# A change to a kernel

A Trainium2 kernel in Tile. Each change is traced through the code before it is run; then its result is given, and at the end why.

## The reference

~~~python
import numpy as np
def setup_inputs():
    batch, seq_len, vocab = 8, 1024, 8192
    logits = np.random.randn(batch, seq_len, vocab).astype(np.float32)
    labels = np.random.randint(0, vocab, (batch, seq_len)).astype(np.int32)
    return {
        "logits": logits,
        "labels": labels,
    }
def reference(logits: np.ndarray, labels: np.ndarray) -> np.ndarray:
    logits_max = np.max(logits, axis=-1, keepdims=True)
    exp_logits = np.exp(logits - logits_max)
    softmax = exp_logits / np.sum(exp_logits, axis=-1, keepdims=True)
    batch, seq_len, vocab = logits.shape
    one_hot = np.zeros_like(logits)
    batch_idx = np.arange(batch)[:, None]
    seq_idx = np.arange(seq_len)[None, :]
    one_hot[batch_idx, seq_idx, labels] = 1.0
    return (softmax - one_hot).astype(np.float32)
import numpy as _np_drawn
_drawn = setup_inputs
def setup_inputs():
    _np_drawn.random.seed(115843249)
    return _drawn()
~~~

## The kernel

This version passes the check below.

~~~python
from contextlib import ExitStack
import concourse.bass as bass
import concourse.tile as tile
from concourse import mybir
from concourse._compat import with_exitstack
P = 128
G = 2
SLOTS = 3
LOADS = "sssrrwwwwwwwwwwwwwwwwwwwwwwwwrrr"
STORES = "rrwwwwwwwwwwwwwwwwwwwwwwwrrrrrrr"
ORDER = "rrbbbbbbbbbbbbbbbbbbbbbbbrrrrrrr"
@with_exitstack
def kernel_body(
    ctx: ExitStack,
    tc: tile.TileContext,
    logits: bass.AP,
    labels: bass.AP,
    out: bass.AP,
):
    nc = tc.nc
    fp32 = mybir.dt.float32
    i32 = mybir.dt.int32
    i16 = mybir.dt.int16
    u8 = mybir.dt.uint8
    bf16 = mybir.dt.bfloat16
    Act = mybir.ActivationFunctionType
    Alu = mybir.AluOpType
    x_nv = logits.flatten_outer_dims()
    o_nv = out.flatten_outer_dims()
    N, V = x_nv.shape
    T = N // P
    B = T // G
    W = V // 4
    lab_bp = labels.rearrange("a b -> (a b)").rearrange("(b q) -> b q", q=G * P)
    x_b = x_nv.rearrange("(b p j) v -> b p j v", p=P, j=G)
    o_b = o_nv.rearrange("(b p j) v -> b p j v", p=P, j=G)
    const = ctx.enter_context(tc.tile_pool(name="const", bufs=1))
    psum = ctx.enter_context(tc.tile_pool(name="psum", bufs=1, space=bass.MemoryType.PSUM))
    X = const.tile([P, SLOTS, G, V], fp32)
    lab_raw = const.tile([B, G * P], labels.dtype)
    lab_f = const.tile([B, G, P], fp32)
    ident = const.tile([B, B], fp32)
    lab = const.tile([P, G, B], i32)
    part = const.tile([P, G, B], i32)
    word = const.tile([P, G, B], fp32)
    unit = const.tile([P, G, B], fp32)
    minus = const.tile([P, G, B], fp32)
    count16 = const.tile([P, W], i16)
    away = const.tile([P, W], bf16)
    m, s, r = (const.tile([P, T], fp32, name=n) for n in ("m", "s", "r"))
    hot = psum.tile([P, G, W], i32)
    lab_ps = hot[:, 0, :].bitcast(fp32)[:, :T].rearrange("p (j b) -> p j b", j=G)
    with tc.tile_critical():
        sem = tc.alloc_semaphore
        got = [[sem(f"got{i}{q}") for q in range(4)] for i in range(SLOTS)]
        put = [[sem(f"put{i}{q}") for q in range(4)] for i in range(SLOTS)]
        lab_got, dve, act, pe, pool = (sem(n) for n in ("lab_got", "dve", "act", "pe", "pool"))
        count = {}
        def run(engine, waits, counter, method, **operands):
            waits = list(dict.fromkeys(waits))
            for w in waits[:-1]:
                engine.wait_ge(*w)
            instruction = getattr(engine, method)(**operands)
            for w in waits[-1:]:
                instruction._wait_ge(*w)
            step = 16 if method == "dma_start" else 1
            instruction.then_inc(counter, step)
            count[counter.name] = count.get(counter.name, 0) + step
            return counter, count[counter.name]
        every, rows = slice(0, P), slice(0, G)
        one = [slice(j, j + 1) for j in range(G)]
        halves = [slice(i, P, 2) for i in range(2)]
        quarters = [slice(i, P, 4) for i in range(4)]
        PIECES = {
            "r": [(every, js) for js in one],
            "s": [(ps, js) for js in one for ps in halves],
            "w": [(every, rows)],
            "h": [(ps, rows) for ps in halves],
            "q": [(ps, rows) for ps in quarters],
        }
        def meets(a, b):
            sets = [[set(range(*d.indices(n))) for d, n in zip(p, (P, G))] for p in (a, b)]
            return all(x & y for x, y in zip(*sets))
        loaded, stored = {}, {}
        maxed, summed, marked, finished, freed = {}, {}, {}, {}, {}
        def load(b):
            loaded[b] = []
            before = stored.get(b - SLOTS, [])
            for q, piece in enumerate(PIECES[LOADS[b]]):
                ps, js = piece
                free = [w for other, w in before if meets(piece, other)]
                queue = nc.scalar if LOADS[b] == "s" and ps == halves[1] else nc.sync
                w = run(
                    queue, free, got[b % SLOTS][q], "dma_start",
                    out=X[ps, b % SLOTS, js, :], in_=x_b[b, ps, js, :],
                )
                loaded[b].append((piece, w))
        def store(t):
            b, j = divmod(t, G)
            stored.setdefault(b, [])
            for q, piece in enumerate(PIECES[STORES[b]]):
                ps, js = piece
                if js.stop != j + 1:
                    continue
                w = run(
                    nc.scalar, [finished[t]], put[b % SLOTS][q], "dma_start",
                    out=o_b[b, ps, js, :], in_=X[ps, b % SLOTS, js, :],
                )
                stored[b].append((piece, w))
        def row(t):
            return X[:, t // G % SLOTS, t % G, :]
        def at(tile_, t):
            return tile_[:, t % G, t // G : t // G + 1]
        def row_max(t):
            b, j = divmod(t, G)
            arrived = {w[0].name: w for piece, w in loaded[b] if meets(piece, (every, one[j]))}
            maxed[t] = run(
                nc.vector, arrived.values(), dve, "tensor_reduce",
                out=m[:, t : t + 1], in_=row(t), axis=mybir.AxisListType.X, op=Alu.max, negate=True,
            )
        def exponentials(t):
            w = run(
                nc.scalar, [maxed[t]], act, "activation",
                out=row(t), in_=row(t), func=Act.Exp, bias=m[:, t : t + 1], scale=1.0,
                accum_out=s[:, t : t + 1],
            )
            summed[t] = w
        def mark(t):
            if t >= T:
                return
            w = run(
                nc.scalar, ([made] if t < G else [freed[t - G]]) + ([marked[t - 1]] if t else []), act, "activation",
                out=away[:], in_=count16[:], func=Act.Abs, bias=at(word, t), scale=1.0,
            )
            marked[t] = run(
                nc.scalar, [w], act, "activation",
                out=hot[:, t % G, :], in_=away[:], func=Act.Relu, bias=at(unit, t), scale=at(minus, t),
            )
        def finish(t, n=1):
            w = run(nc.vector, [summed[t]], dve, "reciprocal", out=r[:, t : t + 1], in_=s[:, t : t + 1])
            bytes_ = hot[:, t % G, :].bitcast(u8)
            for i in range(n):
                c = slice(i * V // n, (i + 1) * V // n)
                last = run(
                    nc.vector, [marked[t], w] if i == 0 else [], dve, "scalar_tensor_tensor",
                    out=row(t)[:, c], in0=row(t)[:, c], scalar=r[:, t : t + 1], in1=bytes_[:, c],
                    op0=Alu.mult, op1=Alu.subtract,
                )
            finished[t] = freed[t] = last
        w_raw = run(nc.scalar, [], lab_got, "dma_start", out=lab_raw[:], in_=lab_bp)
        for b in range(SLOTS):
            load(b)
        w = run(nc.gpsimd, [], pool, "memset", ap=ident[:], constant=0.0)
        w_ident = run(
            nc.gpsimd, [w], pool, "affine_select",
            out=ident[:], in_=ident[:], compare_op=Alu.not_equal, fill=1.0,
            base=0, pattern=[[-1, B]], channel_multiplier=1,
        )
        w_made = run(
            nc.gpsimd, [], pool, "iota", out=count16[:], pattern=[[1, W]], base=0, channel_multiplier=0
        )
        step = mybir.dt.size(labels.dtype) // 4
        lab32 = lab_raw[:].bitcast(i32).rearrange("b (p j s) -> b j p s", j=G, s=step)
        w_lab = run(nc.vector, [w_raw], dve, "tensor_copy", out=lab_f[:], in_=lab32[:, :, :, 0])
        for j in range(G):
            w = run(
                nc.tensor, [w_ident, w_lab], pe, "transpose",
                out=lab_ps[:, j, :], in_=lab_f[:, j, :], identity=ident[:],
            )
        w = run(nc.vector, [w], dve, "tensor_copy", out=lab[:], in_=lab_ps)
        w = run(
            nc.vector, [w], dve, "tensor_scalar",
            out=part[:], in0=lab[:], scalar1=2, scalar2=None, op0=Alu.arith_shift_right,
        )
        w_word = run(
            nc.vector, [w], dve, "tensor_scalar",
            out=word[:], in0=part[:], scalar1=-1.0, scalar2=None, op0=Alu.mult,
        )
        w = run(
            nc.vector, [w_word], dve, "tensor_scalar",
            out=lab[:], in0=lab[:], scalar1=3, scalar2=None, op0=Alu.bitwise_and,
        )
        w = run(
            nc.vector, [w], dve, "tensor_copy", out=minus[:], in_=lab[:]
        )
        powers = [256.0**k for k in range(4)]
        w = run(
            nc.vector, [w], dve, "tensor_scalar",
            out=unit[:], in0=minus[:], scalar1=0.0, scalar2=powers[0], op0=Alu.is_equal, op1=Alu.mult,
        )
        for k in (1, 2, 3):
            w = run(
                nc.vector, [w], dve, "tensor_scalar",
                out=part[:].bitcast(fp32), in0=minus[:], scalar1=float(k),
                scalar2=powers[k], op0=Alu.is_equal, op1=Alu.mult,
            )
            w = run(
                nc.vector, [w], dve, "tensor_tensor",
                out=unit[:], in0=unit[:], in1=part[:].bitcast(fp32), op=Alu.add,
            )
        made_dve = run(
            nc.vector, [w], dve, "tensor_scalar",
            out=minus[:], in0=unit[:], scalar1=-1.0, scalar2=None, op0=Alu.mult,
        )
        nc.scalar.wait_ge(*w_made)
        made = made_dve
        row_max(0)
        exponentials(0)
        mark(0)
        mark(1)
        for b in range(B):
            t0, t1 = b * G, b * G + 1
            nxt = t1 + 1
            if ORDER[b] == "b":
                if t0 not in maxed:
                    row_max(t0)
                    exponentials(t0)
                row_max(t1)
                exponentials(t1)
                finish(t0)
                store(t0)
                mark(t0 + G)
                finish(t1)
                store(t1)
                mark(t1 + G)
                if b + SLOTS < B:
                    load(b + SLOTS)
                continue
            if t0 not in maxed:
                row_max(t0)
                exponentials(t0)
            row_max(t1)
            finish(t0)
            exponentials(t1)
            store(t0)
            mark(t0 + G)
            ahead = nxt < T and ORDER[b + 1] == "r"
            if ahead:
                row_max(nxt)
            finish(t1, 1 if t1 + 1 < T else 2)
            if ahead:
                exponentials(nxt)
            store(t1)
            mark(t1 + G)
            if b + SLOTS < B:
                load(b + SLOTS)
        for b in range(B - SLOTS, B):
            for _, w in stored[b]:
                nc.scalar.wait_ge(*w)
_INS = ['logits', 'labels']
_OUTS = [((8, 1024, 8192), 'float32')]
def kernel(**inputs):
    import numpy as _np
    import concourse.bacc as _bacc
    import concourse.tile as _tile
    from concourse import mybir as _mybir
    from concourse.bass_utils import run_bass_kernel_spmd as _run
    nc = _bacc.Bacc("TRN2", target_bir_lowering=False, num_devices=1)
    arrays, args = {}, []
    for name in _INS:
        a = _np.ascontiguousarray(inputs[name])
        if a.dtype.kind in "iu":
            a = a.astype(_np.int64)
        arrays[f"in_{name}_dram"] = a
        args.append(nc.dram_tensor(f"in_{name}_dram", a.shape, _mybir.dt.from_np(a.dtype), kind="ExternalInput").ap())
    for i, (shape, dtype) in enumerate(_OUTS):
        dt = _mybir.dt.from_np(_np.dtype(dtype))
        args.append(nc.dram_tensor(f"out_{i}_dram", shape, dt, kind="ExternalOutput").ap())
    with _tile.TileContext(nc) as tc:
        kernel_body(tc, *args)
    r = _run(nc, [arrays], core_ids=[0])
    got = tuple(r.results[0][f"out_{i}_dram"] for i in range(len(_OUTS)))
    return got[0]
~~~

## The check

Each version is built for the chip and then run in the instruction-level simulator with its race detector on. The run must end, and the outputs must be finite and agree with the reference within bounds. A version can fail by a data race, a semaphore race, a deadlock, NaN or inf, wrong values, a read of memory that it has not written, or a refusal by the build. The simulator fills memory that was never written with NaN and refuses most reads of bytes that still belong to an earlier tile. Tile gives a tile its slot at its first write; tiles of one tag take their slots in the order in which the code first writes them, while other ready work may be reordered; a deadlock over slots is found when the kernel is built.

## Change 1, to the kernel above

~~~diff
--- before.py
+++ after.py
@@ -30,7 +30,9 @@
     N, V = x_nv.shape
     T = N // P
     B = T // G
-    W = V // 4
+    C = 1664
+    D = V - C
+    W = D // 4
     lab_bp = labels.rearrange("a b -> (a b)").rearrange("(b q) -> b q", q=G * P)
     x_b = x_nv.rearrange("(b p j) v -> b p j v", p=P, j=G)
     o_b = o_nv.rearrange("(b p j) v -> b p j v", p=P, j=G)
@@ -45,7 +47,9 @@
     word = const.tile([P, G, B], fp32)
     unit = const.tile([P, G, B], fp32)
     minus = const.tile([P, G, B], fp32)
-    count16 = const.tile([P, W], i16)
+    count16 = const.tile([P, max(C, W)], i16)
+    flag = const.tile([P, C], bf16)
+    tail = const.tile([P, G, B], fp32)
     away = const.tile([P, W], bf16)
     m, s, r = (const.tile([P, T], fp32, name=n) for n in ("m", "s", "r"))
     hot = psum.tile([P, G, W], i32)
@@ -82,7 +86,7 @@
             sets = [[set(range(*d.indices(n))) for d, n in zip(p, (P, G))] for p in (a, b)]
             return all(x & y for x, y in zip(*sets))
         loaded, stored = {}, {}
-        maxed, summed, marked, finished, freed = {}, {}, {}, {}, {}
+        maxed, summed, inverse, marked, finished, flagged, trimmed, freed = ({} for _ in range(8))
         def load(b):
             loaded[b] = []
             before = stored.get(b - SLOTS, [])
@@ -103,7 +107,7 @@
                 if js.stop != j + 1:
                     continue
                 w = run(
-                    nc.scalar, [finished[t]], put[b % SLOTS][q], "dma_start",
+                    nc.scalar, [finished[t], trimmed[t]], put[b % SLOTS][q], "dma_start",
                     out=o_b[b, ps, js, :], in_=X[ps, b % SLOTS, js, :],
                 )
                 stored[b].append((piece, w))
@@ -130,7 +134,7 @@
                 return
             w = run(
                 nc.scalar, ([made] if t < G else [freed[t - G]]) + ([marked[t - 1]] if t else []), act, "activation",
-                out=away[:], in_=count16[:], func=Act.Abs, bias=at(word, t), scale=1.0,
+                out=away[:], in_=count16[:, :W], func=Act.Abs, bias=at(word, t), scale=1.0,
             )
             marked[t] = run(
                 nc.scalar, [w], act, "activation",
@@ -138,15 +142,33 @@
             )
         def finish(t, n=1):
             w = run(nc.vector, [summed[t]], dve, "reciprocal", out=r[:, t : t + 1], in_=s[:, t : t + 1])
+            inverse[t] = w
             bytes_ = hot[:, t % G, :].bitcast(u8)
             for i in range(n):
-                c = slice(i * V // n, (i + 1) * V // n)
+                c = slice(i * D // n, (i + 1) * D // n)
                 last = run(
                     nc.vector, [marked[t], w] if i == 0 else [], dve, "scalar_tensor_tensor",
                     out=row(t)[:, c], in0=row(t)[:, c], scalar=r[:, t : t + 1], in1=bytes_[:, c],
                     op0=Alu.mult, op1=Alu.subtract,
                 )
             finished[t] = freed[t] = last
+        def scale_tail(t):
+            w = run(
+                nc.scalar, [inverse[t]], act, "activation",
+                out=row(t)[:, D:], in_=row(t)[:, D:], func=Act.Copy, bias=0.0, scale=r[:, t : t + 1],
+            )
+            trimmed[t] = run(
+                nc.gpsimd, [w, flagged[t]], pool, "tensor_tensor",
+                out=row(t)[:, D:], in0=row(t)[:, D:], in1=flag[:], op=Alu.subtract,
+            )
+            flag_tail(t + 1)
+        def flag_tail(t):
+            if t >= T:
+                return
+            flagged[t] = run(
+                nc.gpsimd, [trimmed[t - 1]] if t else [w_made, made], pool, "tensor_scalar",
+                out=flag[:], in0=count16[:, :C], scalar1=at(tail, t), scalar2=None, op0=Alu.is_equal,
+            )
         w_raw = run(nc.scalar, [], lab_got, "dma_start", out=lab_raw[:], in_=lab_bp)
         for b in range(SLOTS):
             load(b)
@@ -157,7 +179,7 @@
             base=0, pattern=[[-1, B]], channel_multiplier=1,
         )
         w_made = run(
-            nc.gpsimd, [], pool, "iota", out=count16[:], pattern=[[1, W]], base=0, channel_multiplier=0
+            nc.gpsimd, [], pool, "iota", out=count16[:], pattern=[[1, max(C, W)]], base=0, channel_multiplier=0
         )
         step = mybir.dt.size(labels.dtype) // 4
         lab32 = lab_raw[:].bitcast(i32).rearrange("b (p j s) -> b j p s", j=G, s=step)
@@ -172,6 +194,10 @@
             nc.vector, [w], dve, "tensor_scalar",
             out=part[:], in0=lab[:], scalar1=2, scalar2=None, op0=Alu.arith_shift_right,
         )
+        w = run(
+            nc.vector, [w], dve, "tensor_scalar",
+            out=tail[:], in0=lab[:], scalar1=-float(D), scalar2=None, op0=Alu.add,
+        )
         w_word = run(
             nc.vector, [w], dve, "tensor_scalar",
             out=word[:], in0=part[:], scalar1=-1.0, scalar2=None, op0=Alu.mult,
@@ -206,6 +232,7 @@
         made = made_dve
         row_max(0)
         exponentials(0)
+        flag_tail(0)
         mark(0)
         mark(1)
         for b in range(B):
@@ -218,9 +245,11 @@
                 row_max(t1)
                 exponentials(t1)
                 finish(t0)
+                scale_tail(t0)
                 store(t0)
+                finish(t1)
+                scale_tail(t1)
                 mark(t0 + G)
-                finish(t1)
                 store(t1)
                 mark(t1 + G)
                 if b + SLOTS < B:
@@ -232,6 +261,7 @@
             row_max(t1)
             finish(t0)
             exponentials(t1)
+            scale_tail(t0)
             store(t0)
             mark(t0 + G)
             ahead = nxt < T and ORDER[b + 1] == "r"
@@ -240,6 +270,7 @@
             finish(t1, 1 if t1 + 1 < T else 2)
             if ahead:
                 exponentials(nxt)
+            scale_tail(t1)
             store(t1)
             mark(t1 + G)
             if b + SLOTS < B:
~~~

### Trace

1. The diff, hunk by hunk.
- Sizes: `C = 1664`, `D = V - C` = 6528, `W = D // 4` = 1632 (was 2048). This resizes `away` and the PSUM tile `hot`.
- Tiles: `count16` becomes [128, 1664] i16; `flag` [128, 1664] bf16 and `tail` [128, 2, 32] fp32 are new.
- Dictionaries `inverse`, `flagged`, `trimmed` are added.
- `store` also waits on `trimmed[t]`.
- `mark` reads `count16[:, :W]`.
- `finish` covers columns 0 to D and records `inverse[t]`.
- `scale_tail` (ScalarE, then GpSimd) and `flag_tail` (GpSimd) cover columns D to V, on counters `act` and `pool`.
- The iota is 1664 wide; a VectorE instruction fills `tail`.
- The main loop places `flag_tail(0)` and the `scale_tail` calls; in the `b` branch `mark(t0 + G)` moves after `finish(t1)`.

2. SBUF space, in bytes per partition. N = 8192, T = 64, B = 32. X is 3·2·8192·4 = 196608. `lab_raw` (int64) is 2048, `lab_f` 1024, `ident` 128, five [2, 32] tiles 1280, `tail` 256, `count16` 3328, `flag` 3328, `away` 3264, and m, s, r 768. The sum is 212032. The Trainium skill's SBUF page gives about 208 KiB usable, 212992. Every size is a multiple of 32, so it fits with less than 1 KiB left.

3. Who writes `tail` before it is read? `out=tail[:], in0=lab[:], scalar1=-float(D)` waits for the `part` instruction, which follows the copy into `lab`. It precedes the `bitwise_and` that overwrites `lab`, and `word` waits on it, so the overwrite follows. `word` also needs `part`: the `dve` counter rises on one engine, so the later value includes it. `flag_tail(0)` waits on `[w_made, made]`; `made` is the last setup instruction on VectorE. `tail` and `count16` are both complete.

4. Values in the tail. For label 8191, `tail` is 1663, the last iota value; for label 6528 it is 0. For a smaller label it is negative and the flag is zero everywhere. In the head, labels at or above 6528 give word index at least 1632, which no counted position matches, so Relu leaves zero. The last `finish` with n = 2 cuts at 3264, inside 6528. The arithmetic holds.

5. Can `flag` be overwritten while in use? `trimmed[t]` waits on `[w, flagged[t]]`; `flag_tail(t + 1)` waits on `trimmed[t]`. For t = 0, 1 and 63 the chain is serial, ending at `if t >= T`. Each GpSimd read is fenced by a semaphore.

6. The row itself. ScalarE's Copy waits on `inverse[t]`, whose reciprocal waited on `summed[t]`, so both `r` and the exponentials are complete. GpSimd waits on that Copy. VectorE writes columns below 6528 and the other two touch columns from 6528 up, so their bytes are disjoint. The store waits on both. All GpSimd operands are SBUF, so the no-PSUM rule is met.

7. Does any new wait form a cycle? In the `b` branch, ScalarE issues Copy(t1), then a store waiting for GpSimd's `trimmed[t1]`. GpSimd needs Copy(t1), issued earlier, and `flagged[t1]`, which needs only earlier trims. VectorE's `finish(t1)` needs `marked[t1]` and `summed[t1]`, both issued before. In the `r` branch `exponentials(t1)` precedes Copy(t0). No cycle appears. Counters `act`, `dve` and `pool` each rise from one engine, so no foreign increment meets a wait.

8. PSUM layout of `hot = psum.tile([P, G, W], i32)`. Before, each j took 2048·4 = 8192 bytes, exactly four banks: j = 0 in banks 0–3, j = 1 in banks 4–7. Now each j takes 6528 bytes. Row j = 0 spans bytes 0–6527 and row j = 1 spans 6528–13055. Bank 3 is bytes 6144–8191. It now holds the last 384 bytes of j = 0 and the first 1664 bytes of j = 1. `lab_ps` remains in bank 0, ordered by the setup chain.

9. Is a ScalarE write of one row ordered against a VectorE read of the other? The mark of t waits on `freed[t - G]` and `marked[t - 1]`; `finish(t)` waits on `marked[t]` and its reciprocal. These protect one parity only. The PSUM page of the Trainium skill says that two engines on one bank and 32-partition quadrant collide, even at disjoint columns, and that VectorE reading against ScalarE writing is among the measured pairs. All four quadrants are used on both sides.

10. First trip. ScalarE issues `exponentials(0)`, `mark(0)`, `mark(1)`. VectorE issues `row_max(1)` and then `finish(0)`, waiting for `summed[0]` and `marked[0]`. The Relu of `mark(1)` writes bytes from 6528 in bank 3; `finish(0)` reads bytes through 6527 in bank 3. No wait on `marked[1]` precedes that read. The long `row_max(1)` may separate them in time, but no semaphore does.

11. Next, b = 0, branch `r`: `mark(2)` needs `freed[0]` and `marked[1]`, and writes row 0. `finish(1)` reads row 1 and waits on `marked[1]`, `summed[1]`. Neither names the other.

12. Middle trip, b = 10, t0 = 20, t1 = 21. Does the moved `mark(t0 + G)` close the gap? ScalarE now reaches `mark(22)` after Copy(21), which waits on `inverse[21]`. That is the reciprocal issued before the large `scalar_tensor_tensor`, not `finished[21]`. Then Abs waits on `freed[20]` and `marked[21]`, both already met. At 0.96 GHz the VectorE instruction over 6528 elements with a PSUM input lasts about 6.8 µs. Copy takes near 1.7 µs and Abs near 1.6 µs, so Relu(22), writing row 0 through bank 3, starts about 3.3 µs into the read of row 1. The two instructions overlap. `store(21)`, which waits on `finished[21]`, stands after `mark(22)` on ScalarE and so does not help.

13. Last trips: for t0 = 62, `mark(64)` returns at once, so the last pair has no new write. The fault lies in the earlier ones.

14. Weighing. Space, values, tail ordering and slot cycles close. What remains is bank 3, split between the two parities by the new 6528-byte stride, with cross-parity accesses from ScalarE and VectorE that no semaphore orders. In the middle trips those instructions overlap. The forecast is a PSUM bank conflict reported as a data race; the doubt is that the bytes themselves are disjoint, so a detector going by bytes alone would let it through.

Verdict before the run: it fails with a data race (chance of passing: 19 in 100).

### Result

The version failed with a data race.

~~~text
PsumBankConflict: PSUM bank conflict (core 0): Activation WRITE(hot_77) and the earlier DVE READ(hot_77) both use PSUM bank 3, partitions 0-31, and nothing orders them: the earlier instruction is DVE instruction #19 and engine Activation is only synchronized with DVE instructions through #16.
Prior Instruction I-132 : DVE TensorScalarPtr wait:S[dve]>=18 out=[dt.float32@X_61_set:[[49152, 128], [1, 6528]]] in=[dt.float32@X_61_set:[[49152, 128], [1, 6528]], dt.float32@r_76_set:[[64, 128], [1, 1]], dt.uint8@hot_77_set:[[13056, 128], [1, 6528]]] op0=AluOpType.mult reverse0=False op1=AluOpType.subtract reverse1=False apply_transpose=False is_tensor_scalar_addr=False is_scalar_tensor_tensor=True is_tensor_tensor_scan=False negate_second_output=False  update:S[dve]++1
Current Instruction I-127 : ACT Activation wait:S[act]>=4 out=[dt.int32@hot_77_set+1632:[[3264, 128], [1, 1632]]] in=[dt.bfloat16@away_73_set:[[1632, 128], [1, 1632]], dt.float32@unit_68_set+32:[[64, 128], [1, 1]], dt.float32@minus_69_set+32:[[64, 128], [1, 1]], 0] func=ActivationFunctionType.Relu  update:S[act]++1
~~~

## Trying a fix

Steps 8 and 10 found this: I-127 is `mark(1)`'s Relu, writing from element 1632, byte 6528, in bank 3; I-132 is `finish(0)` reading 6528 bytes, ending in bank 3. The two rows of `hot` must start on separate banks again, at the old 2048-word stride.

~~~diff
--- before.py
+++ after.py
@@ -53,5 +53,5 @@
     away = const.tile([P, W], bf16)
     m, s, r = (const.tile([P, T], fp32, name=n) for n in ("m", "s", "r"))
-    hot = psum.tile([P, G, W], i32)
+    hot = psum.tile([P, G, V // 4], i32)
     lab_ps = hot[:, 0, :].bitcast(fp32)[:, :T].rearrange("p (j b) -> p j b", j=G)
     with tc.tile_critical():
@@ -139,5 +139,5 @@
             marked[t] = run(
                 nc.scalar, [w], act, "activation",
-                out=hot[:, t % G, :], in_=away[:], func=Act.Relu, bias=at(unit, t), scale=at(minus, t),
+                out=hot[:, t % G, :W], in_=away[:], func=Act.Relu, bias=at(unit, t), scale=at(minus, t),
             )
         def finish(t, n=1):
~~~

Row 0 keeps to banks 0–3 and row 1 to banks 4–7, using the 16 KiB of PSUM as before the change, so cross-parity accesses share no bank. Relu writes 1632 words, and `bytes_` is read only below 6528, so the unwritten padding is never read. SBUF is unchanged. The remaining doubt is a second fault in the GpSimd tail, such as its mixed-dtype subtraction or a semaphore order, which the early stop may have hidden. Chance of passing: 90 in 100.

The patched version passed the check.

The pass confirms both patched lines together and also clears the GpSimd tail that the early stop left untested. The patched version was not run on a chip. The patch cures the fault without an added wait and keeps the whole split; only the smaller PSUM tile is given up, 1664 unused bytes per row. "must start on separate banks" is too strong: waits between `finish` of one row and `mark` of the other could order them as well.

## Why change 1 failed

The deciding rule is on the Trainium skill's PSUM page: two engines in one bank and quadrant at the same time collide, even at disjoint columns. Before the change `W = V // 4` gave each row of `hot` four whole banks, so the waits kept per parity were enough.

A chip would be harmed whenever both engines access bank 3 in one quadrant at the same time: that page says the collision raises an error and corrupts data. No chip run is shown.

The trace in hindsight. Step 13 is wrong to conclude "The fault lies in the earlier ones". `mark(64)` does return at once, but `mark(63)`, issued at b = 30 after `exponentials(62)`, waits on `freed[61]` and `marked[62]`. `finish(62)` waits on `marked[62]` and, through its reciprocal, `summed[62]`. In the failing version the last pair is unordered too.

Step 1 misplaces one call: `flag_tail(0)` stands before the main loop, not in it.

The overlap in step 12, repeated in step 14, is a timing estimate; the message shows only missing order. Even by those figures only the instructions overlap: the read of row 1 spends its first 1664 elements, about 1.7 µs, in bank 3, and Relu(22) starts about 3.3 µs in, so a meeting in bank 3 is not shown there. Step 14's doubt over disjoint bytes is settled: the checker goes by bank. The pass of the patched version agrees with steps 3 to 7.

To carry over. When a change alters the layout of a PSUM tile whose rows are handed between engines separately, check whether two rows now touch the same 2048-byte bank in one quadrant; if they do, per-row waits alone may leave accesses to the shared bank unordered.
